# A change to a kernel

A Trainium2 kernel in raw Bass. Each change is traced through the code before it is run; then its result is given, and at the end why.

## The inputs

From the reference program:

~~~python
D_MODEL = 1024
BATCH = 1
SEQ = 256
DEPTH = 4
N_MIXERS = 3
FOX_HEADS = 16
FOX_HEAD_DIM = D_MODEL // FOX_HEADS
Q_BLOCK = 128
S5_GROUP = 16
S5_GROUPS = D_MODEL // S5_GROUP
S5_STATE = 64
SCAN_CHUNK = 128
POOL_WINDOWS = (2, 4, 8, 16)
POOL_GROUP = D_MODEL // len(POOL_WINDOWS)
D_FF = ((8 * D_MODEL + 3 * 256 - 1) // (3 * 256)) * 256
DN_ALPHA = (2.0 * DEPTH) ** 0.25
DN_BETA = (8.0 * DEPTH) ** -0.25
LN_EPS = 1e-5
N_FOX = (DEPTH + 2) // 3
N_S5 = (DEPTH + 1) // 3
N_POOL = DEPTH // 3
kernel_name = "fox_s5_pool_interleaved_deepnorm"
_drawn_inputs = setup_inputs
def setup_inputs(seed: int = 0) -> dict:
    key = jax.random.key(seed)
    ks = jax.random.split(key, 32)
    f32 = jnp.float32
    def nrm(k, shape, sc):
        return jax.random.normal(k, shape, f32) * sc
    d = D_MODEL
    a_im_base = math.pi * jnp.arange(S5_STATE, dtype=f32)
    return {
        "x": nrm(ks[0], (BATCH, SEQ, d), 1.0),
        "ln_g": 1.0 + nrm(ks[1], (DEPTH, 2, d), 0.02),
        "ln_b": nrm(ks[2], (DEPTH, 2, d), 0.02),
        "fox_w_qkv": nrm(ks[3], (N_FOX, d, 3 * d), d ** -0.5),
        "fox_w_f": nrm(ks[4], (N_FOX, d, FOX_HEADS), 0.1 * d ** -0.5),
        "fox_b_f": jax.random.uniform(ks[5], (N_FOX, FOX_HEADS), f32, 1.0, 6.0),
        "fox_w_o": nrm(ks[6], (N_FOX, d, d), DN_BETA * d ** -0.5),
        "s5_w_in": nrm(ks[7], (N_S5, d, d), d ** -0.5),
        "s5_a_re": -0.5 + nrm(ks[8], (N_S5, S5_GROUPS, S5_STATE), 0.01),
        "s5_a_im": a_im_base + nrm(ks[9], (N_S5, S5_GROUPS, S5_STATE), 0.01),
        "s5_log_dt": jax.random.uniform(ks[10], (N_S5, S5_GROUPS), f32, math.log(1e-3), math.log(1e-1)),
        "s5_b_re": nrm(ks[11], (N_S5, S5_GROUPS, S5_STATE, S5_GROUP), (2 * S5_GROUP) ** -0.5),
        "s5_b_im": nrm(ks[12], (N_S5, S5_GROUPS, S5_STATE, S5_GROUP), (2 * S5_GROUP) ** -0.5),
        "s5_c_re": nrm(ks[13], (N_S5, S5_GROUPS, S5_GROUP, S5_STATE), S5_STATE ** -0.5),
        "s5_c_im": nrm(ks[14], (N_S5, S5_GROUPS, S5_GROUP, S5_STATE), S5_STATE ** -0.5),
        "s5_d": nrm(ks[15], (N_S5, d), 1.0),
        "s5_w_glu": nrm(ks[16], (N_S5, d, 2 * d), DN_BETA * d ** -0.5),
        "s5_b_glu": nrm(ks[17], (N_S5, 2 * d), 0.02),
        "pool_w_in": nrm(ks[18], (N_POOL, d, d), d ** -0.5),
        "pool_w_grp": nrm(ks[19], (N_POOL, len(POOL_WINDOWS), POOL_GROUP, POOL_GROUP), POOL_GROUP ** -0.5),
        "pool_scale": 1.0 + nrm(ks[20], (N_POOL, d), 0.02),
        "pool_w_out": nrm(ks[21], (N_POOL, d, d), DN_BETA * d ** -0.5),
        "ffn_w1": nrm(ks[22], (DEPTH, d, D_FF), d ** -0.5),
        "ffn_w3": nrm(ks[23], (DEPTH, d, D_FF), d ** -0.5),
        "ffn_w2": nrm(ks[24], (DEPTH, D_FF, d), DN_BETA * D_FF ** -0.5),
    }
def setup_inputs(seed=0):
    import zlib
    import numpy as np
    out = dict(_drawn_inputs(seed))
    spreads = {}
    factors = {'fox_w_f': 37.087,
     's5_a_re': 64.0,
     's5_a_im': 64.0,
     's5_log_dt': 64.0,
     's5_b_re': 64.0,
     's5_b_im': 64.0,
     's5_c_re': 64.0,
     's5_c_im': 64.0,
     's5_b_glu': 28.294,
     'pool_scale': 76.324}
    for name, (base, spread) in spreads.items():
        noise = np.random.default_rng([zlib.crc32(name.encode()), seed]).standard_normal(out[name].shape)
        drawn = base * np.exp(spread * noise) if base else spread * noise
        out[name] = __import__('jax').numpy.asarray(drawn.astype(out[name].dtype))
    for name, factor in factors.items():
        out[name] = (out[name] * factor).astype(out[name].dtype)
    return out
~~~

## The kernel

This version passes the check below. Parts that the changes do not touch are left out, as marked.

~~~python
from contextlib import ExitStack
import numpy as np
import concourse.bass as bass
from concourse import mybir
F32 = mybir.dt.float32
F32R = mybir.dt.float32r
I32 = mybir.dt.int32
ALU = mybir.AluOpType
ACT = mybir.ActivationFunctionType
AX_X = mybir.AxisListType.X
P = 128
SEQ = 256
D = 1024
KC = D // P
TM = SEQ // P
HALF = 512
DEPTH = 4
D_FF = 2816
FCH = D_FF // P
HEADS, HD = 16, 64
PAIRS = HEADS // 2
GROUPS, GC, ST = 64, 16, 64
# ... lines 23 to 25 left out
ALPHA = (2.0 * DEPTH) ** 0.25
# ... lines 27 to 29 left out
SPL = 3
T_FOX = KC + 2 * PAIRS + KC
T_S5 = KC + 2 * KC
T_POOL = KC + 2 + KC
T_FFN = 3 * FCH
MIXERS = ("fox", "s5", "pool", "fox")
MIX_TILES = {"fox": T_FOX, "s5": T_S5, "pool": T_POOL}
# ... lines 37 to 48 left out
TWO_PI = (6.28125, 0.0019350051879882812, 3.019916e-07)
MAGIC = 12582912.0
# ... lines 51 to 65 left out
def build(nc, t, layers=DEPTH, last_ffn=True):
# ... lines 67 to 72 left out
    n_ln = 2 * layers
    with ExitStack() as ctx:
        def sb(name, shape, dt=F32):
            return ctx.enter_context(nc.sbuf_tensor(name, shape, dt))
        def sem(name):
            return ctx.enter_context(nc.semaphore(name))
        bank = [ctx.enter_context(nc.psum_tensor(f"bank{i}", [P, HALF], F32)) for i in range(8)]
        cst = sb("cst", [P, C_N])
        raw = sb("raw", [P, RAW, D])
        whi = sb("whi", [P, SPL, D], F32R)
        wlo = sb("wlo", [P, SPL, D], F32R)
        x_tm = sb("x_tm", [P, TM, D])
        xhi = sb("xhi", [P, KC, SEQ], F32R)
        xlo = sb("xlo", [P, KC, SEQ], F32R)
        silu = sb("silu", [P, SEQ])
        hval = sb("hval", [P, SEQ])
        hhi = sb("hhi", [P, 2, SEQ], F32R)
        hlo = sb("hlo", [P, 2, SEQ], F32R)
        ln_col = sb("ln_col", [P, 2, 2 * DEPTH, KC])
        stats = sb("stats", [P, TM, 2, 6])
# ... lines 93 to 98 stand in the diff
        bf = sb("bf", [HEADS, 2])
# ... lines 100 to 108 left out
        ohi, olo = overlay(("ohi", [P, KC, SEQ], F32R), ("olo", [P, KC, SEQ], F32R))
        cosT, sinT = overlay(("cosT", [P, GROUPS, NBLK], F32), ("sinT", [P, GROUPS, NBLK], F32))
        sb("held", [P, 2 * KC * SEQ])
        qa, ka, vt, sc, pT, zg, ones = overlay(
            ("qa", [KQ, HEADS, SEQ], F32), ("ka", [KQ, HEADS, SEQ], F32), ("vt", [P, TM, D], F32),
            ("sc", [P, 2, 3 * P], F32), ("pT", [P, 2, 3 * P], F32), ("zg", [HEADS, 4, SEQ], F32), ("ones", [HEADS, SEQ], F32))
# ... lines 115 to 118 left out
        res = slot[0][:, :].rearrange("p (m d) -> p m d", m=TM)
        xval = slot[4][:, :].rearrange("p (b c) -> p b c", b=4)
        gb = slot[2][:, :].rearrange("p (k d) -> p k d", k=2)
        raw_landed = [sem(f"raw_landed{i}") for i in range(RAW)]
        w_hi, w_lo, w_used = sem("w_hi"), sem("w_lo"), sem("w_used")
# ... lines 124 to 131 stand in the diff
        dve_own, act_own, pool_own = sem("dve_own"), sem("act_own"), sem("pool_own")
        stored = sem("stored")
        gate_ps, gate_z, gate_l, ka_rows, qa_rows = sem("gate_ps"), sem("gate_z"), sem("gate_l"), sem("ka_rows"), sem("qa_rows")
        v_sb, q_sb, k_sb = sem("v_sb"), sem("q_sb"), sem("k_sb")
        s_ps, s_sb, e_sb, p_sb = sem("s_ps"), sem("s_sb"), sem("e_sb"), sem("p_sb")
        pT_ps, pT_sb, o_ps, ohi_sb, olo_sb = sem("pT_ps"), sem("pT_sb"), sem("o_ps"), sem("ohi_sb"), sem("olo_sb")
        prm_act, prm_dve = sem("prm_act"), sem("prm_dve")
# ... lines 139 to 146 left out
        glu_ps, sig_sb, glu_sb = sem("glu_ps"), sem("sig_sb"), sem("glu_sb")
# ... lines 148 to 190 left out
        def _(pool):
# ... lines 192 to 199 left out
            def step(ins):
                own[0] += 1
                ins.then_inc(pool_own, 1)
                pool.wait_ge(pool_own, own[0])
# ... lines 204 to 214 left out
                def r(i, n=1):
                    return slot[0][:, i * G:(i + n) * G]
# ... lines 217 to 282 left out
            for l in range(layers):
# ... lines 284 to 293 left out
                for k in range(2):
# ... lines 295 to 298 left out
                    for q in range(2):
                        pool.dma_start(gb[:, q, :], t["ln_row"][q, n].partition_broadcast(P)).then_inc(gb_landed, 16)
                    if n == 1 and layers > 1:
                        s5_tables()
                    pool.wait_ge(gb_landed, 32 * (n + 1))
# ... lines 304 to 310 stand in the diff
        @block.scalar
        def _(act):
            nxt = [0]
            own = [0]
            def step(ins):
                own[0] += 1
                ins.then_inc(act_own, 1)
                act.wait_ge(act_own, own[0])
            def hi(c, k=0):
                act.wait_ge(raw_landed[c % RAW], 16 * (c // RAW + 1) + 16 * k)
                if c >= SPL:
                    act.wait_ge(w_used, c - SPL + 1 + RAW * k)
                nc.scalar.activation(whi[:, c % SPL, :], raw[:, c % RAW, :], ACT.Copy).then_inc(w_hi, 1)
            def hi_to(c):
# ... lines 325 to 340 stand in the diff
                E0 = FCH * l
                def chunk(c, k=0, dc=0):
                    t0 = T0 + 3 * c
# ... lines 344 to 357 left out
                act.wait_ge(w_used, T0 + 3 * c)
                nc.scalar.activation(silu[:, :], bank[4][:, 0:SEQ], ACT.Silu).then_inc(silu_ready, 1)
# ... lines 360 to 366 stand in the diff
                act.wait_ge(gate_z, f + 1)
                step(nc.scalar.activation(zg[:, 2, :], zg[:, 1, :], ACT.Exp, scale=-1.0))
# ... lines 369 to 374 stand in the diff
                E1 = PAIRS * f
                E2 = HEADS * f
                for j in range(PAIRS + 2):
# ... lines 378 to 391 left out
                    if 1 <= j <= PAIRS:
                        for s in range(2):
# ... lines 394 to 396 left out
                            nc.scalar.activation(sc[:, s, P:3 * P], sc[:, s, P:3 * P], ACT.Exp, scale=0.125,
                                                 bias=smx[:, s, 3:4], accum_out=smx[:, s, 5:6]).then_inc(e_sb, 1)
# ... lines 399 to 405 stand in the diff
                for c in range(KC):
                    hi_to(T0 + c + 2)
                    act.wait_ge(wb_ps, 2 * c + 1)
                    nc.scalar.copy(BT[:, 8 * c:8 * c + 4, :], bank[4 + (2 * c) % 4][:, :].rearrange("p (g n) -> p g n", g=4)).then_inc(bt_sb, 1)
# ... lines 410 to 447 left out
                for b in range(4):
                    act.wait_ge(yT_ps, b + 1)
# ... lines 450 to 456 stand in the diff
                        else:
                            act.wait_ge(w_used, T0 + KC + (j + 1) * KC)
                        nc.scalar.activation(slot[1][:, (2 * j + m) * HALF:(2 * j + m + 1) * HALF], bank[4 * j + 2 * m + 1][:, :], ACT.Sigmoid).then_inc(sig_sb, 1)
            def poolmix(l):
                T0 = starts[l]
                act.wait_ge(later_landed, 16 * len(LATER))
                act.wait_ge(pads_zero, 1)
                for c in range(KC):
                    hi_to(T0 + c + 2)
                    act.wait_ge(w_used, T0 + c + 1)
# ... lines 467 to 474 left out
                for c in range(2):
                    hi_to(T0 + KC + c + 2)
                    for e in range(4):
                        q = 4 * c + e
                        if e < 3:
                            act.wait_ge(pg_ps, 3 * c + e + 1)
# ... lines 481 to 494 stand in the diff
                kind = MIXERS[l]
# ... lines 496 to 498 left out
                elif kind == "s5":
# ... lines 500 to 512 stand in the diff
            own = [0]
            V = nc.vector
            def step(ins):
                own[0] += 1
                ins.then_inc(dve_own, 1)
                dve.wait_ge(dve_own, own[0])
            def lo(c, k=0):
                dve.wait_ge(w_hi, c + 1 + RAW * k)
                V.tensor_tensor(wlo[:, c % SPL, :], raw[:, c % RAW, :], whi[:, c % SPL, :].bitcast(F32), ALU.subtract).then_inc(w_lo, 1)
            def lo_to(c):
# ... lines 523 to 576 stand in the diff
                def gate(c, k=0):
                    dve.wait_ge(silu_ready, E0 + c + 1 + 2 * k)
                    dve.wait_ge(w_used, T0 + 3 * c + (1 if c else 2) + RAW * k)
# ... lines 580 to 595 left out
                chunk(FCH - 2)
# ... lines 597 to 609 stand in the diff
                step(V.memset(ones[:, :], 1.0))
                dve.wait_ge(gate_l, f + 1)
                step(V.scalar_tensor_tensor(zg[:, 1, :], zg[:, 2, :], 8.0, zg[:, 3, :], ALU.mult, ALU.add))
                step(V.tensor_tensor_scan(zg[:, 0, :], ones[:, :], zg[:, 1, :], 0.0, ALU.mult, ALU.add))
# ... lines 614 to 619 stand in the diff
                for j in range(PAIRS + 2):
# ... lines 621 to 643 left out
                            V.tensor_scalar(smx[:, s, 2:4], smx[:, s, 0:2], -0.125, None, ALU.mult).then_inc(s_sb, 1)
# ... lines 645 to 651 stand in the diff
                step(V.tensor_scalar(a, a, MAGIC, None, ALU.subtract))
                step(V.tensor_scalar(a, a, -127.0, 128.0, ALU.max, ALU.min))
                step(V.scalar_tensor_tensor(b, a, -LN2_HI, x, ALU.mult, ALU.add))
                step(V.scalar_tensor_tensor(b, a, -LN2_LO, b, ALU.mult, ALU.add))
                step(V.tensor_scalar(ci.bitcast(I32), a, 127.0, float(1 << 23), ALU.add, ALU.mult))
                step(V.tensor_scalar(y, b, EXP_C[0], None, ALU.mult))
                for cf in EXP_C[1:] + [1.0]:
                    step(V.scalar_tensor_tensor(y, y, cf, b, ALU.add, ALU.mult))
                step(V.tensor_scalar(y, y, 1.0, None, ALU.add))
                step(V.tensor_tensor(y, y, ci, ALU.mult))
            def cmul(yr, yi, ar, ai, br, bi, t1, t2):
                step(V.tensor_tensor(t1, ar, br, ALU.mult))
                step(V.tensor_tensor(t2, ai, bi, ALU.mult))
                step(V.tensor_tensor(yr, t1, t2, ALU.subtract))
# ... lines 666 to 693 stand in the diff
                    lo_to(T0 + c + 2)
                    dve.wait_ge(wb_ps, 2 * c + 2)
                    V.tensor_copy(BT[:, 8 * c + 4:8 * c + 8, :], bank[5 + (2 * c) % 4][:, :].rearrange("p (g n) -> p g n", g=4)).then_inc(bt_sb2, 1)
                dve.wait_ge(x_ready, TM * 2 * l)
# ... lines 698 to 700 left out
                def r(i):
                    return slot[4][:, i * G:(i + 1) * G]
# ... lines 703 to 745 left out
                for j in range(4):
# ... lines 747 to 750 left out
                    V.tensor_tensor(Hs[:, q, 1:NBLK], rot[:, q, 0:NBLK - 1], tmp0[:, q, 0:NBLK - 1], ALU.add).then_inc(hs_sb, 1)
                dve.wait_ge(y_ps, 4)
                step(V.memset(ones_row, 1.0))
                for b in range(4):
# ... lines 755 to 768 stand in the diff
                dve.wait_ge(pads_zero, 1)
# ... lines 770 to 794 left out
                V.tensor_tensor(olo[:, c - 1, :], slot[3][:, ((c - 1) % 2) * SEQ:((c - 1) % 2 + 1) * SEQ], ohi[:, c - 1, :].bitcast(F32), ALU.subtract).then_inc(plo_sb, 1)
                for c in range(2):
                    lo_to(T0 + KC + c + 2)
                    for e in range(4):
# ... lines 799 to 836 stand in the diff
                    ins = mm(dst, wl, bhi[:, kc, :], start=False, stop=(i == len(chunks) - 1))
                return ins
            def tm(c, a_hi, a_lo, banks, first, last, done=None):
                s = c % SPL
                for m in range(TM):
                    cols = slice(m * P, (m + 1) * P)
                    for j in range(2):
                        mm(banks[2 * m + j][:, :], a_hi[:, cols], whi[:, s, j * HALF:(j + 1) * HALF], start=first, stop=False)
                    for j in range(2):
                        mm(banks[2 * m + j][:, :], a_hi[:, cols], wlo[:, s, j * HALF:(j + 1) * HALF], start=False, stop=False)
                    for j in range(2):
                        ins = mm(banks[2 * m + j][:, :], a_lo[:, cols], whi[:, s, j * HALF:(j + 1) * HALF], start=False, stop=last)
# ... lines 849 to 870 stand in the diff
                acc = bank[0:4]
                def up(c, k=0, first=False):
                    t0 = T0 + (3 * c - 1 if not first else 0)
# ... lines 874 to 893 stand in the diff
                down(0, first=True)
                up(2)
                down(1)
                with pe.Fori(0, (FCH - 4) // 2) as k:
                    up(3, k)
                    down(2, k)
# ... lines 900 to 918 stand in the diff
                        pe.wait_ge(w_lo, tq + 1)
# ... lines 920 to 950 left out
                    if j >= 2:
# ... lines 952 to 954 left out
                        for s in range(2):
# ... lines 956 to 959 left out
                            ins = mm(o[dst, P:SEQ], vt[:, 1, h * HD:(h + 1) * HD], pT[:, s, SEQ:3 * P], start=False, stop=True)
# ... lines 961 to 976 stand in the diff
                            pe.wait_ge((bt_sb, bt_sb2)[i], c - 1)
                        for g in range(4):
                            ins = nc.tensor.transpose(bank[4 + (2 * c + i) % 4][:, g * P:(g + 1) * P], BT[:, 8 * c + 4 * i + g, :], ident)
                        ins.then_inc(wb_ps, 1)
                pe.wait_ge(bt_sb, KC)
# ... lines 982 to 1033 left out
                    ins.then_inc(yT_ps, 1)
                T1 = T0 + KC
                pe.wait_ge(ylo_sb, 4)
                pe.wait_ge(bglu_landed, 16)
                for j in range(2):
                    banks = bank[4 * j:4 * j + 4]
                    for m in range(TM):
                        for v in range(2):
                            mm(banks[2 * m + v][:, :], ones_row, bglu[:, v * D + j * HALF:v * D + (j + 1) * HALF], start=True, stop=False)
                    for c in range(KC):
                        pe.wait_ge(w_lo, T1 + j * KC + c + 1)
                        def done(m, ins):
                            if m == 0:
                                ins.then_inc(glu_ps, 1)
                        ins = tm(T1 + j * KC + c, ohi[:, c, :], olo[:, c, :], banks, False, c == KC - 1, done if c == KC - 1 else None)
# ... lines 1049 to 1060 stand in the diff
                    pe.wait_ge(w_lo, T1 + c + 1)
                    for gl in range(2):
                        gi = 2 * c + gl
                        pe.wait_ge(plo_sb, 2 * gi + 2)
                        for e in range(2):
# ... lines 1066 to 1072 left out
                            else:
# ... lines 1074 to 1083 stand in the diff
            n = 0
# ... lines 1085 to 1101 left out
    def fm(a, c):
        tiles.append(a[:, c * P:(c + 1) * P].reshape(KC, P, P).transpose(1, 0, 2).reshape(P, D))
    def tm(a, kc):
        tiles.append(a[kc * P:(kc + 1) * P, :])
    seen = {"fox": 0, "s5": 0, "pool": 0}
    for l, kind in enumerate(MIXERS):
# ... lines 1108 to 1149 left out
    are, aim, ldt = w["s5_a_re"][0], w["s5_a_im"][0], w["s5_log_dt"][0]
    br, bi = w["s5_b_re"][0], w["s5_b_im"][0]
    cr, ci = (w[k][0].transpose(0, 2, 1) for k in ("s5_c_re", "s5_c_im"))
    ldt = np.broadcast_to(ldt[:, None], are.shape)
# ... lines 1154 to 1181 left out
~~~

## The check

Each version is built for the chip and then run in the instruction-level simulator with its race detector on. The run must end, and the outputs must be finite and agree with the reference within bounds. A version can fail by a data race, a semaphore race, a deadlock, NaN or inf, wrong values, a read of memory that it has not written, or a refusal by the build. The simulator fills memory that was never written with NaN and refuses most reads of bytes that still belong to an earlier tile.

## Change 1, to the kernel above

~~~diff
--- before.py
+++ after.py
@@ -93,6 +93,7 @@
         mv = sb("mv", [P, TM, 2])
         std = sb("std", [P, TM, 1])
         rstd = sb("rstd", [P, TM, 1])
+        nmr = sb("nmr", [P, 1])
         slot = [sb(f"slot{i}", [P, 2 * D]) for i in range(5)]
         smx = sb("smx", [P, 2, 8])
         wf = sb("wf", [P, 2, KC, HEADS])
@@ -124,8 +125,10 @@
         small_landed = sem("small_landed")
         later_landed, x_landed, bglu_landed = sem("later_landed"), sem("x_landed"), sem("bglu_landed")
         sub_done = sem("sub_done")
-        var_ready, std_ready, xn_ready = sem("var_ready"), sem("std_ready"), sem("xn_ready")
-        xnT_ready, xval_ready, xhi_ready, xT_ready = sem("xnT_ready"), sem("xval_ready"), sem("xhi_ready"), sem("xT_ready")
+        var_ready, std_ready, rstd_ready = sem("var_ready"), sem("std_ready"), sem("rstd_ready")
+        xn_ready = [sem("xn0_ready"), sem("xn1_ready")]
+        xval_ready = [sem("xval_dve"), sem("xval_act")]
+        xnT_ready, xhi_ready, xT_ready = sem("xnT_ready"), sem("xhi_ready"), sem("xT_ready")
         gb_landed, x_ready = sem("gb_landed"), sem("x_ready")
         silu_ready = sem("silu_ready")
         h_ready, hhi_ready, hlo_ready = sem("h_ready"), sem("hhi_ready"), sem("hlo_ready")
@@ -304,7 +307,7 @@
                     if n == n_ln - 1:
                         break
                     for m in range(TM):
-                        pool.wait_ge(xn_ready, TM * n + m + 1)
+                        pool.wait_ge(xn_ready[m], n + 1)
                         step(TT(x_tm[:, m, :], res[:, m, :], gb[:, 0, :], ALU.mult))
                         TT(x_tm[:, m, :], x_tm[:, m, :], gb[:, 1, :], ALU.add).then_inc(x_ready, 1)
                     n += 1
@@ -325,16 +328,31 @@
                 while nxt[0] <= min(c, n_tiles - 1):
                     hi(nxt[0])
                     nxt[0] += 1
-            def ln(n, nexttile):
+            def ln(n, ahead):
                 if n >= 0:
                     nc.scalar.preload_act_table(ACT.Sqrt)
                     for m in range(TM):
                         act.wait_ge(var_ready, TM * n + m + 1)
                         nc.scalar.activation(std[:, m, :], mv[:, m, 1:2], ACT.Sqrt, bias=cst[:, C_EPS:C_EPS + 1]).then_inc(std_ready, 1)
+                        if m == 0 and n < n_ln - 1:
+                            act.wait_ge(rstd_ready, n + 1)
+                            nc.scalar.activation(res[:, 0, :], res[:, 0, :], ACT.Identity, scale=rstd[:, 0, :], bias=nmr[:, :]).then_inc(xn_ready[0], 1)
                     if n == n_ln - 1:
                         return
+                hi_to(ahead)
                 for b in range(4):
-                    act.wait_ge(xval_ready, 4 * (n + 1) + b + 1)
+                    if b % 2:
+                        act.wait_ge(xnT_ready, 4 * (n + 1) + b + 1)
+                        for q in range(2):
+                            cols = slice(q * SEQ, (q + 1) * SEQ)
+                            k = 2 * b + q
+                            if n < 0:
+                                ins = nc.scalar.copy(xval[:, b, cols], bank[4 + b][:, cols])
+                            else:
+                                ins = nc.scalar.activation(xval[:, b, cols], bank[4 + b][:, cols], ACT.Identity,
+                                                           scale=ln_col[:, 0, n, k:k + 1], bias=ln_col[:, 1, n, k:k + 1])
+                        ins.then_inc(xval_ready[1], 1)
+                    act.wait_ge(xval_ready[b % 2], 2 * (n + 1) + b // 2 + 1)
                     nc.scalar.activation(xhi[:, 2 * b:2 * b + 2, :], xval[:, b, :].rearrange("p (k t) -> p k t", k=2), ACT.Copy).then_inc(xhi_ready, 1)
             def ffn(l):
                 T0 = starts[l] + MIX_TILES[MIXERS[l]]
@@ -360,7 +378,7 @@
                 act.wait_ge(h_ready, E0 + c + 1)
                 nc.scalar.activation(hhi[:, c % 2, :], hval[:, :], ACT.Copy).then_inc(hhi_ready, 1)
                 nxt[0] = T0 + T_FFN - 1
-                hi_to(T0 + T_FFN + 1)
+                hi_to(T0 + T_FFN)
             def fox(l, f):
                 T0 = starts[l]
                 hi_to(T0 + 2)
@@ -369,6 +387,9 @@
                 nc.scalar.activation(zg[:, 2, :], zg[:, 2, :], ACT.Ln, bias=1.0).then_inc(gate_l, 1)
                 for c in range(KC):
                     hi_to(T0 + c + 2)
+                if l == 0 and layers > 1:
+                    act.wait_ge(prm_dve, 1)
+                    nc.scalar.activation(slot[0][:, 6 * GROUPS:8 * GROUPS], slot[0][:, 4 * GROUPS:6 * GROUPS], ACT.Sin).then_inc(prm_act, 1)
                 for j in range(2):
                     act.wait_ge(w_used, T0 + KC)
                     nc.scalar.copy(vt[:, 0, j * HALF:(j + 1) * HALF], bank[j][:, :]).then_inc(v_sb, 1)
@@ -399,7 +420,7 @@
                     if j >= 2:
                         act.wait_ge(o_ps, E1 + j - 1)
                         nc.scalar.copy(ohi[:, j - 2, :], bank[2 + j % 2][:, 0:SEQ]).then_inc(ohi_sb, 1)
-                for c in range(KC):
+                for c in range(KC - 1):
                     hi_to(T0 + KC + 2 * PAIRS + c + 2)
             def s5(l):
                 T0 = starts[l]
@@ -450,7 +471,7 @@
                     nc.scalar.copy(ohi[:, 2 * b:2 * b + 2, :], bank[4 + b][:, :].rearrange("p (k t) -> p k t", k=2)).then_inc(yhi_sb, 1)
                 for j in range(2):
                     for c in range(KC):
-                        hi_to(T0 + KC + j * KC + c + 2)
+                        hi_to(min(T0 + KC + j * KC + c + 2, T0 + T_S5))
                     for m in range(TM):
                         if m == 0:
                             act.wait_ge(glu_ps, j + 1)
@@ -481,14 +502,10 @@
                         else:
                             act.wait_ge(w_used, T0 + KC + c + 1)
                         nc.scalar.activation(xhi[:, q, :], bank[4 + q % 4][:, 0:SEQ], ACT.Copy, scale=pscale[:, q:q + 1]).then_inc(zhi_sb, 1)
-                for c in range(KC):
+                for c in range(KC - 1):
                     hi_to(T0 + KC + 2 + c + 2)
             act.wait_ge(small_landed, 16 * len(FIRST))
-            if layers > 1:
-                act.wait_ge(prm_dve, 1)
-                nc.scalar.activation(slot[0][:, 6 * GROUPS:8 * GROUPS], slot[0][:, 4 * GROUPS:6 * GROUPS], ACT.Sin).then_inc(prm_act, 1)
-            hi_to(1)
-            ln(-1, 0)
+            ln(-1, 2)
             n = 0
             f = 0
             for l in range(layers):
@@ -500,13 +517,15 @@
                     s5(l)
                 else:
                     poolmix(l)
-                ln(n, 0)
+                end = starts[l] + MIX_TILES[kind]
+                ln(n, end + 1)
                 ffn(l)
-                ln(n + 1, 0)
+                ln(n + 1, end + T_FFN + 2)
                 n += 2
-            act.wait_ge(x_ready, 2 * (n_ln - 1) + TM)
-            act.dma_start(t["out"].rearrange("(m p) d -> p m d", m=TM), x_tm[:, :, :]).then_inc(stored, 16)
-            act.wait_ge(stored, 16)
+            for m in range(TM):
+                act.wait_ge(x_ready, TM * (n_ln - 1) + m + 1)
+                act.dma_start(t["out"][m * P:(m + 1) * P, :], x_tm[:, m, :]).then_inc(stored, 16)
+            act.wait_ge(stored, 16 * TM)
         @block.vector
         def _(dve):
             nxt = [0]
@@ -523,54 +542,67 @@
                 while nxt[0] <= min(c, n_tiles - 1):
                     lo(nxt[0])
                     nxt[0] += 1
-            def ln(n, last_tile=None, src=None):
+            def residual(n, m, j, src):
+                if n > 0 and j == 0:
+                    dve.wait_ge(x_ready, TM * (n - 1) + m + 1)
+                cols = slice(j * HALF, (j + 1) * HALF)
+                step(V.scalar_tensor_tensor(res[:, m, cols], x_tm[:, m, cols], ALPHA, src, ALU.mult, ALU.add))
+                return V.bn_stats(stats[:, m, j, :], res[:, m, cols])
+            def mean_rstd(n, m):
+                dve.wait_ge(std_ready, TM * n + m + 1)
+                step(V.reciprocal(rstd[:, m, :], std[:, m, :]))
+            def ln(n, ahead, last_tile=None, glu=None):
                 if n >= 0:
-                    in_psum = src is None
-                    if in_psum:
-                        src = lambda m, j: bank[2 * m + j][:, :]
                     if n == 0 and layers > 1:
                         dve.wait_ge(lam_ready, 1)
                     for m in range(TM):
-                        if n > 0:
-                            dve.wait_ge(x_ready, TM * (n - 1) + m + 1)
-                        if n == 0:
-                            dve.wait_ge(x_landed, 16)
-                        if in_psum and m == 0:
-                            dve.wait_ge(sub_done, n + (1 if n < 2 else 0))
-                        if in_psum and m == 1:
-                            dve.wait_ge(w_used, last_tile + 1)
                         for j in range(2):
-                            cols = slice(j * HALF, (j + 1) * HALF)
-                            step(V.scalar_tensor_tensor(res[:, m, cols], x_tm[:, m, cols], ALPHA, src(m, j), ALU.mult, ALU.add))
-                            ins = V.bn_stats(stats[:, m, j, :], res[:, m, cols])
+                            if glu is None:
+                                b = 2 * m + j
+                                if b < 3:
+                                    dve.wait_ge(sub_done, 3 * (n - (1 if n > 2 else 0)) + b + 1)
+                                else:
+                                    dve.wait_ge(w_used, last_tile + 1)
+                                ins = residual(n, m, j, bank[b][:, :])
+                            elif j == 1:
+                                ins = residual(n, m, j, glu(m, j))
+                            if m == 1 and j == 0 and n < n_ln - 1:
+                                mean_rstd(n, 0)
+                                V.tensor_scalar(nmr[:, :], mv[:, 0, 0:1], rstd[:, 0, :], -1.0, ALU.mult, ALU.mult).then_inc(rstd_ready, 1)
                         step(ins)
                         V.bn_aggr(mv[:, m, :], stats[:, m, :, :]).then_inc(var_ready, 1)
-                    for m in range(TM):
-                        dve.wait_ge(std_ready, TM * n + m + 1)
-                        step(V.reciprocal(rstd[:, m, :], std[:, m, :]))
-                        V.tensor_scalar(res[:, m, :], res[:, m, :], mv[:, m, 0:1], rstd[:, m, :], ALU.subtract, ALU.mult).then_inc(xn_ready, 1)
                     if n == n_ln - 1:
                         dve.wait_ge(gb_landed, 32 * n_ln)
                         for m in range(TM):
-                            dve.wait_ge(xn_ready, TM * n + m + 1)
-                            step(V.tensor_tensor(x_tm[:, m, :], res[:, m, :], gb[:, 0, :], ALU.mult))
-                            V.tensor_tensor(x_tm[:, m, :], x_tm[:, m, :], gb[:, 1, :], ALU.add).then_inc(x_ready, 1)
+                            dve.wait_ge(var_ready, TM * n + m + 1)
+                            step(V.scalar_tensor_tensor(x_tm[:, m, :], res[:, m, :], mv[:, m, 0:1], gb[:, 0, :], ALU.subtract, ALU.mult))
+                            mean_rstd(n, m)
+                            V.scalar_tensor_tensor(x_tm[:, m, :], x_tm[:, m, :], rstd[:, m, :], gb[:, 1, :], ALU.mult, ALU.add).then_inc(x_ready, 1)
                         return
+                    mean_rstd(n, 1)
+                    V.tensor_scalar(res[:, 1, :], res[:, 1, :], mv[:, 1, 0:1], rstd[:, 1, :], ALU.subtract, ALU.mult).then_inc(xn_ready[1], 1)
+                lo_to(ahead)
                 if n == 1 and layers > 1:
                     dve.wait_ge(tables, 1)
-                for b in range(4):
+                def x_lo(b):
+                    dve.wait_ge(xval_ready[b % 2], 2 * (n + 1) + b // 2 + 1)
+                    dve.wait_ge(xhi_ready, 4 * (n + 1) + b + 1)
+                    V.tensor_tensor(xlo[:, 2 * b:2 * b + 2, :], xval[:, b, :].rearrange("p (k t) -> p k t", k=2),
+                                    xhi[:, 2 * b:2 * b + 2, :].bitcast(F32), ALU.subtract).then_inc(xT_ready, 1)
+                for b in (0, 2):
                     dve.wait_ge(xnT_ready, 4 * (n + 1) + b + 1)
                     if n < 0:
-                        V.tensor_copy(xval[:, b, :], bank[4 + b][:, :]).then_inc(xval_ready, 1)
+                        V.tensor_copy(xval[:, b, :], bank[4 + b][:, :]).then_inc(xval_ready[0], 1)
                     else:
                         for q in range(2):
                             cols = slice(q * SEQ, (q + 1) * SEQ)
                             ins = V.tensor_scalar(xval[:, b, cols], bank[4 + b][:, cols], ln_col[:, 0, n, 2 * b + q:2 * b + q + 1],
                                                   ln_col[:, 1, n, 2 * b + q:2 * b + q + 1], ALU.mult, ALU.add)
-                        ins.then_inc(xval_ready, 1)
-                    dve.wait_ge(xhi_ready, 4 * (n + 1) + b + 1)
-                    V.tensor_tensor(xlo[:, 2 * b:2 * b + 2, :], xval[:, b, :].rearrange("p (k t) -> p k t", k=2),
-                                    xhi[:, 2 * b:2 * b + 2, :].bitcast(F32), ALU.subtract).then_inc(xT_ready, 1)
+                        ins.then_inc(xval_ready[0], 1)
+                    if b == 0:
+                        x_lo(0)
+                for b in (1, 2, 3):
+                    x_lo(b)
             def ffn(l):
                 T0 = starts[l] + MIX_TILES[MIXERS[l]]
                 E0 = FCH * l
@@ -597,13 +629,13 @@
                 gate(FCH - 1)
                 gate_lo(FCH - 1)
                 nxt[0] = T0 + T_FFN - 1
-                lo_to(T0 + T_FFN + 1)
+                lo_to(T0 + T_FFN)
             def fox(l, f):
                 T0 = starts[l]
                 E1, E2 = PAIRS * f, HEADS * f
                 lo_to(T0 + 2)
                 dve.wait_ge(gate_ps, f + 1)
-                step(V.tensor_scalar(zg[:, 0, :], bank[7][0:HEADS, 0:SEQ], bf[:, f:f + 1], None, ALU.add))
+                step(V.tensor_scalar(zg[:, 0, :], bank[3][0:HEADS, 0:SEQ], bf[:, f:f + 1], None, ALU.add))
                 step(V.tensor_scalar(zg[:, 3, :], zg[:, 0, :], -1.0, None, ALU.mult))
                 V.tensor_tensor(zg[:, 1, :], zg[:, 0, :], zg[:, 3, :], ALU.max).then_inc(gate_z, 1)
                 step(V.tensor_scalar(zg[:, 3, :], zg[:, 3, :], 0.0, 8.0, ALU.max, ALU.mult))
@@ -614,6 +646,8 @@
                 V.tensor_copy(ka[HD:KQ, :, :], zg[:, 0, :].unsqueeze(1).to_broadcast([HEADS, HEADS, SEQ])).then_inc(ka_rows, 1)
                 for c in range(KC):
                     lo_to(T0 + c + 2)
+                    if l == 0 and layers > 1:
+                        s5_angles(c)
                 dve.wait_ge(w_used, T0 + KC)
                 for j in range(2):
                     V.tensor_copy(vt[:, 1, j * HALF:(j + 1) * HALF], bank[2 + j][:, :]).then_inc(v_sb, 1)
@@ -645,7 +679,7 @@
                     if j >= 2:
                         dve.wait_ge(ohi_sb, E1 + j - 1)
                         V.tensor_tensor(olo[:, j - 2, :], bank[2 + j % 2][:, 0:SEQ], ohi[:, j - 2, :].bitcast(F32), ALU.subtract).then_inc(olo_sb, 1)
-                for c in range(KC):
+                for c in range(KC - 1):
                     lo_to(T0 + KC + 2 * PAIRS + c + 2)
             def vexp(y, x, a, b, ci):
                 step(V.tensor_scalar(a, x, 1.4426950408889634, MAGIC, ALU.mult, ALU.add))
@@ -666,28 +700,34 @@
                 step(V.tensor_tensor(t1, ar, bi, ALU.mult))
                 step(V.tensor_tensor(t2, ai, br, ALU.mult))
                 step(V.tensor_tensor(yi, t1, t2, ALU.add))
-            def s5_angles():
+            def s5_angles(part):
                 def r(i, n=1):
                     return slot[0][:, i * GROUPS:(i + n) * GROUPS]
                 ar, ai, ldt = prm[:, 0, :], prm[:, 1, :], prm[:, 2, :]
                 dt, th, den, t1, mag, t2 = r(0), r(1), r(2), r(3), r(8), r(10)
-                vexp(dt, ldt, t1, t2, r(9))
-                step(V.tensor_tensor(th, ai, dt, ALU.mult))
-                step(V.tensor_tensor(r(11), ar, dt, ALU.mult))
-                vexp(mag, r(11), t1, t2, r(9))
-                step(V.tensor_scalar(t1, th, 1.0 / (2 * np.pi), MAGIC, ALU.mult, ALU.add))
-                step(V.tensor_scalar(t1, t1, MAGIC, None, ALU.subtract))
-                for cpart in TWO_PI:
-                    step(V.scalar_tensor_tensor(th, t1, -cpart, th, ALU.mult, ALU.add))
-                step(V.tensor_scalar(r(4), th, np.pi, -np.pi, ALU.min, ALU.max))
-                step(V.tensor_scalar(t1, r(4), np.pi / 2, -2 * np.pi, ALU.is_gt, ALU.mult))
-                step(V.scalar_tensor_tensor(t2, r(4), np.pi / 2, t1, ALU.add, ALU.add))
-                step(V.tensor_scalar(r(5), t2, np.pi, -np.pi, ALU.min, ALU.max))
-                step(V.tensor_tensor(t1, ar, ar, ALU.mult))
-                step(V.tensor_tensor(t2, ai, ai, ALU.mult))
-                step(V.tensor_tensor(t1, t1, t2, ALU.add))
-                V.reciprocal(den, t1).then_inc(prm_dve, 1)
-            def s5(l):
+                if part == 0:
+                    vexp(dt, ldt, t1, t2, r(9))
+                if part == 1:
+                    step(V.tensor_tensor(th, ai, dt, ALU.mult))
+                    step(V.tensor_tensor(r(11), ar, dt, ALU.mult))
+                if part == 2:
+                    vexp(mag, r(11), t1, t2, r(9))
+                if part == 3:
+                    step(V.tensor_scalar(t1, th, 1.0 / (2 * np.pi), MAGIC, ALU.mult, ALU.add))
+                    step(V.tensor_scalar(t1, t1, MAGIC, None, ALU.subtract))
+                    for cpart in TWO_PI:
+                        step(V.scalar_tensor_tensor(th, t1, -cpart, th, ALU.mult, ALU.add))
+                    step(V.tensor_scalar(r(4), th, np.pi, -np.pi, ALU.min, ALU.max))
+                if part == 4:
+                    step(V.tensor_scalar(t1, r(4), np.pi / 2, -2 * np.pi, ALU.is_gt, ALU.mult))
+                    step(V.scalar_tensor_tensor(t2, r(4), np.pi / 2, t1, ALU.add, ALU.add))
+                    step(V.tensor_scalar(r(5), t2, np.pi, -np.pi, ALU.min, ALU.max))
+                if part == 5:
+                    step(V.tensor_tensor(t1, ar, ar, ALU.mult))
+                    step(V.tensor_tensor(t2, ai, ai, ALU.mult))
+                    step(V.tensor_tensor(t1, t1, t2, ALU.add))
+                    V.reciprocal(den, t1).then_inc(prm_dve, 1)
+            def s5(l, n):
                 T0 = starts[l]
                 G = GROUPS
                 for c in range(KC):
@@ -755,14 +795,18 @@
                     dve.wait_ge(yhi_sb, b + 1)
                     V.tensor_tensor(olo[:, 2 * b:2 * b + 2, :], bank[4 + b][:, :].rearrange("p (k t) -> p k t", k=2),
                                     ohi[:, 2 * b:2 * b + 2, :].bitcast(F32), ALU.subtract).then_inc(ylo_sb, 1)
+                def glu(m, j):
+                    dve.wait_ge(sig_sb, 2 * j + m + 1)
+                    q = slice((2 * j + m) * HALF, (2 * j + m + 1) * HALF)
+                    step(V.tensor_tensor(slot[3][:, q], bank[4 * j + 2 * m][:, :], slot[1][:, q], ALU.mult))
+                    return slot[3][:, q]
                 for j in range(2):
                     for c in range(KC):
-                        lo_to(T0 + KC + j * KC + c + 2)
+                        lo_to(min(T0 + KC + j * KC + c + 2, T0 + T_S5))
                     for m in range(TM):
-                        dve.wait_ge(sig_sb, 2 * j + m + 1)
-                        q = slice((2 * j + m) * HALF, (2 * j + m + 1) * HALF)
-                        ins = V.tensor_tensor(slot[3][:, q], bank[4 * j + 2 * m][:, :], slot[1][:, q], ALU.mult)
-                        step(ins)
+                        if j == 0:
+                            residual(n, m, 0, glu(m, 0))
+                return glu
             def poolmix(l):
                 T0 = starts[l]
                 V.memset(slot[1][:, 0:6 * 272], 0.0).then_inc(pads_zero, 1)
@@ -799,38 +843,39 @@
                         q = 4 * c + e
                         dve.wait_ge(zhi_sb, q + 1)
                         V.scalar_tensor_tensor(xlo[:, q, :], bank[4 + q % 4][:, 0:SEQ], pscale[:, q:q + 1], xhi[:, q, :].bitcast(F32), ALU.mult, ALU.subtract).then_inc(zlo_sb, 1)
-                for c in range(KC):
+                for c in range(KC - 1):
                     lo_to(T0 + KC + 2 + c + 2)
             dve.wait_ge(small_landed, 16 * len(FIRST))
-            if layers > 1:
-                s5_angles()
-            lo_to(1)
-            ln(-1)
+            ln(-1, 2)
             n = 0
             f = 0
             for l in range(layers):
                 kind = MIXERS[l]
-                src = None
+                glu = None
                 if kind == "fox":
                     fox(l, f)
                     f += 1
                 elif kind == "s5":
-                    s5(l)
-                    src = lambda m, j: slot[3][:, (2 * j + m) * HALF:(2 * j + m + 1) * HALF]
+                    glu = s5(l, n)
                 else:
                     poolmix(l)
-                ln(n, starts[l] + MIX_TILES[kind] - 1, src)
+                end = starts[l] + MIX_TILES[kind]
+                ln(n, end + 1, end - 1, glu)
                 ffn(l)
-                ln(n + 1, starts[l] + MIX_TILES[kind] + T_FFN - 1)
+                ln(n + 1, end + T_FFN + 2, end + T_FFN - 1)
                 n += 2
         @block.tensor
         def _(pe):
             mm = nc.tensor.matmul
-            def fm(c, k, dst, bhi, blo, chunks=None, w_at=None, last=True):
+            def x_split(n, kc):
+                if n is not None and kc % 2 == 0:
+                    pe.wait_ge(xT_ready, 4 * n + kc // 2 + 1)
+            def fm(c, k, dst, bhi, blo, chunks=None, w_at=None, n=None):
                 chunks = list(range(KC)) if chunks is None else chunks
                 w_at = (lambda i: slice(i * P, (i + 1) * P)) if w_at is None else w_at
                 s = c % SPL
                 for i, kc in enumerate(chunks):
+                    x_split(n, kc)
                     wh, wl = whi[:, s, w_at(i)], wlo[:, s, w_at(i)]
                     mm(dst, wh, bhi[:, kc, :], start=(i == 0), stop=False)
                     mm(dst, wh, blo[:, kc, :], start=False, stop=False)
@@ -849,22 +894,33 @@
                     if done is not None:
                         done(m, ins)
                 return ins
+            def tm_end(acts, ready):
+                ready(0)
+                for i, b in ((0, 0), (0, 1), (1, 0), (1, 1), (0, 2), (1, 2), (0, 3), (1, 3)):
+                    if (i, b) == (1, 0):
+                        ready(1)
+                    c, a_hi, a_lo = acts[i]
+                    m, s = b // 2, c % SPL
+                    cols, half = slice(m * P, (m + 1) * P), slice(b % 2 * HALF, (b % 2 + 1) * HALF)
+                    mm(bank[b][:, :], a_hi[:, cols], whi[:, s, half], start=False, stop=False)
+                    mm(bank[b][:, :], a_hi[:, cols], wlo[:, s, half], start=False, stop=False)
+                    ins = mm(bank[b][:, :], a_lo[:, cols], whi[:, s, half], start=False, stop=(i == 1))
+                    if b == 3:
+                        used(ins)
+                    elif i == 1:
+                        ins.then_inc(sub_done, 1)
             def used(ins):
                 ins.then_inc(w_used, 1)
             def lnT(n, src):
-                for b in range(4):
-                    for q in range(2):
-                        for m in range(TM):
-                            if b == 0 and q == 0 and n >= 0:
-                                pe.wait_ge(xn_ready, TM * n + m + 1)
+                for m in range(TM):
+                    if n >= 0:
+                        pe.wait_ge(xn_ready[m], n + 1)
+                    for b in range(4):
+                        for q in range(2):
                             ins = nc.tensor.transpose(bank[4 + b][:, q * SEQ + m * P:q * SEQ + (m + 1) * P],
                                                       src[:, m, (2 * b + q) * P:(2 * b + q + 1) * P], ident)
-                    ins.then_inc(xnT_ready, 1)
-            def sub(n):
-                def done(m, ins):
-                    if m == 0:
-                        ins.then_inc(sub_done, 1)
-                return done
+                        if m == TM - 1:
+                            ins.then_inc(xnT_ready, 1)
             def ffn(l, n):
                 T0 = starts[l] + MIX_TILES[MIXERS[l]]
                 E0 = FCH * l
@@ -874,20 +930,18 @@
                     pe.wait_ge(w_lo, t0 + 1 + RAW * k)
                     if E0 + c >= 1:
                         pe.wait_ge(silu_ready, E0 + c + 2 * k)
-                    if first:
-                        pe.wait_ge(xT_ready, 4 * (n + 1))
-                    ins = fm(t0, k, bank[4][:, 0:SEQ], xhi, xlo)
+                    ins = fm(t0, k, bank[4][:, 0:SEQ], xhi, xlo, n=n if first else None)
                     used(ins)
                     pe.wait_ge(w_lo, t0 + 2 + RAW * k)
                     if E0 + c >= 1:
                         pe.wait_ge(h_ready, E0 + c + 2 * k)
                     ins = fm(t0 + 1, k, bank[5][:, 0:SEQ], xhi, xlo)
                     used(ins)
-                def down(c, k=0, t=None, first=False, last=False):
-                    t = T0 + 3 * c + 4 if t is None else t
+                def down(c, k=0, first=False):
+                    t = T0 + 3 * c + 4
                     pe.wait_ge(w_lo, t + 1 + RAW * k)
                     pe.wait_ge(hlo_ready, E0 + c + 1 + 2 * k)
-                    ins = tm(t, hhi[:, c % 2, :], hlo[:, c % 2, :], acc, first, last, sub(n) if last else None)
+                    ins = tm(t, hhi[:, c % 2, :], hlo[:, c % 2, :], acc, first, False)
                     used(ins)
                 up(0, first=True)
                 up(1)
@@ -900,19 +954,27 @@
                     up(4, k)
                     down(3, k)
                 up(FCH - 1)
-                down(FCH - 2)
-                down(FCH - 1, t=T0 + T_FFN - 1, last=True)
+                t, h = T0 + T_FFN - 2, FCH - 2
+                def ready(i):
+                    pe.wait_ge(w_lo, t + i + 1)
+                    pe.wait_ge(hlo_ready, E0 + h + i + 1)
+                tm_end([(t + i, hhi[:, (h + i) % 2, :], hlo[:, (h + i) % 2, :]) for i in range(2)], ready)
             def fox(l, f, n):
                 T0 = starts[l]
                 E1, E2 = PAIRS * f, HEADS * f
-                pe.wait_ge(xT_ready, 4 * (n + 1) )
                 for kc in range(KC):
-                    ins = mm(bank[7][0:HEADS, 0:SEQ], wf[:, f, kc, :], xval[:, kc // 2, (kc % 2) * SEQ:(kc % 2 + 1) * SEQ], start=(kc == 0), stop=(kc == KC - 1))
+                    b = kc // 2
+                    if kc % 2 == 0:
+                        pe.wait_ge(xval_ready[b % 2], 2 * n + b // 2 + 1)
+                    ins = mm(bank[3][0:HEADS, 0:SEQ], wf[:, f, kc, :], xval[:, kc // 2, (kc % 2) * SEQ:(kc % 2 + 1) * SEQ], start=(kc == 0), stop=(kc == KC - 1))
                 ins.then_inc(gate_ps, 1)
                 for c in range(KC):
                     pe.wait_ge(w_lo, T0 + c + 1)
-                    ins = tm(T0 + c, xhi[:, c, :], xlo[:, c, :], bank[0:4], c == 0, c == KC - 1)
-                    used(ins)
+                    x_split(n, c)
+                    def logits_read(m, ins):
+                        if m == 0:
+                            pe.wait_ge(gate_z, f + 1)
+                    used(tm(T0 + c, xhi[:, c, :], xlo[:, c, :], bank[0:4], c == 0, c == KC - 1, logits_read if c == 0 else None))
                 for j in range(PAIRS + 2):
                     tq = T0 + KC + 2 * j
                     if j < PAIRS:
@@ -961,16 +1023,17 @@
                         ins.then_inc(o_ps, 1)
                 T1 = T0 + KC + 2 * PAIRS
                 pe.wait_ge(olo_sb, E1 + PAIRS)
-                for c in range(KC):
+                for c in range(KC - 2):
                     pe.wait_ge(w_lo, T1 + c + 1)
-                    ins = tm(T1 + c, ohi[:, c, :], olo[:, c, :], bank[0:4], c == 0, c == KC - 1, sub(n) if c == KC - 1 else None)
-                    used(ins)
+                    used(tm(T1 + c, ohi[:, c, :], olo[:, c, :], bank[0:4], c == 0, False))
+                tm_end([(T1 + c, ohi[:, c, :], olo[:, c, :]) for c in (KC - 2, KC - 1)],
+                       lambda i: pe.wait_ge(w_lo, T1 + KC - 2 + i + 1))
             def s5(l, n):
                 T0 = starts[l]
-                pe.wait_ge(xT_ready, 4 * (n + 1))
                 pe.wait_ge(tables, 1)
                 for c in range(KC):
                     pe.wait_ge(w_lo, T0 + c + 1)
+                    x_split(n, c)
                     used(tm(T0 + c, xhi[:, c, :], xlo[:, c, :], bank[0:4], c == 0, c == KC - 1))
                     for i in range(2):
                         if c >= 2:
@@ -1049,12 +1112,11 @@
                         used(ins)
             def poolmix(l, n):
                 T0 = starts[l]
-                pe.wait_ge(xT_ready, 4 * (n + 1))
                 for c in range(KC):
                     pe.wait_ge(w_lo, T0 + c + 1)
                     if c >= 2:
                         pe.wait_ge(pu_sb, c - 1)
-                    ins = fm(T0 + c, 0, bank[c % 2][:, 0:SEQ], xhi, xlo)
+                    ins = fm(T0 + c, 0, bank[c % 2][:, 0:SEQ], xhi, xlo, n=n if c == 0 else None)
                     used(ins)
                 T1 = T0 + KC
                 for c in range(2):
@@ -1074,10 +1136,11 @@
                                 ins.then_inc(pg_ps, 1)
                 T2 = T1 + 2
                 pe.wait_ge(zlo_sb, KC)
-                for c in range(KC):
+                for c in range(KC - 2):
                     pe.wait_ge(w_lo, T2 + c + 1)
-                    ins = tm(T2 + c, xhi[:, c, :], xlo[:, c, :], bank[0:4], c == 0, c == KC - 1, sub(n) if c == KC - 1 else None)
-                    used(ins)
+                    used(tm(T2 + c, xhi[:, c, :], xlo[:, c, :], bank[0:4], c == 0, False))
+                tm_end([(T2 + c, xhi[:, c, :], xlo[:, c, :]) for c in (KC - 2, KC - 1)],
+                       lambda i: pe.wait_ge(w_lo, T2 + KC - 2 + i + 1))
             pe.wait_ge(small_landed, 16 * len(FIRST))
             pe.wait_ge(x_landed, 16)
             lnT(-1, x_tm)
~~~

### Trace

1. The hunks in order.
- Buffers: `nmr` [P,1] is new.
- Semaphores: `rstd_ready` is new; `xn_ready[0/1]` and `xval_ready[0/1]` replace single ones.
- Pool: waits `xn_ready[m]` at n+1.
- ACT `ln`: normalises `res[:, 0, :]`, prefetches weights to `ahead`, and evacuates banks 5 and 7 into `xval`.
- ACT prefetch bounds shrink by one; `Sin` moves into `fox`; the store becomes two DMAs.
- DVE: `residual`, `mean_rstd`, new `ln`; gate logits come from bank 3; `s5_angles` is cut into parts; `s5` returns `glu`.
- PE: `x_split`, `tm_end`, `lnT` with m outermost, logits in bank 3.

2. Prefetch counts. Does each phase still start with the same tiles? Fox used to reach T0+KC+2*PAIRS+7+2 = end+1. It now reaches end, and `ln(n, end + 1)` supplies end+1. S5 and pool match. After `ffn`, tile `end+T_FFN` is reached and `ln` adds two more. `hi(end+T_FFN+2)` waits `w_used` at end+T_FFN, which means all tiles so far, and the last `used` in `tm_end` reaches it. No cycle appears.

3. `tm_end` order: (0,0),(0,1),(1,0),(1,1),(0,2),(1,2),(0,3),(1,3). Tile 0 is marked used at (0,3), its last read, and tile 1 at (1,3). `sub_done` rises at banks 0, 1 and 2, so three per LN. DVE waits for 3*(n - (n>2)) + b + 1: n=0 gives 1..3, n=1 gives 4..6, and n=3 gives 7..9 because s5 at n=2 adds none. Bank 3 uses `w_used` at `last_tile + 1`. In `ffn`, t = T0+T_FFN-2 = T0+3*20+4, the old tile of `down(20)`. The counts agree.

4. Gate logits in bank 3. Does `tm` overwrite them before DVE reads? `logits_read` at m=0 makes PE wait `gate_z` at f+1 before m=1 writes banks 2 and 3. `gate_z` follows the stepped read of bank 3. In layer 3 the new logits wait `xval_ready[0]`, which DVE raises after its bank 3 residual read at n=5. Closed.

5. `s5_angles` inside fox. Parts 0 to 5 run at c=0..5 on DVE, and the ACT `Sin` waits `prm_dve` after its own prefetch to T0+9. ACT's prefetch needs `w_used` only up to T0+7. That needs DVE's low tiles up to T0+6, reached by c=4, before any wait on `Sin`. The first `res` write still waits `lam_ready`. Pool's part before that is left out, but no printed wait of DVE or ACT in this stretch depends on it.

6. Removed `x_landed` wait on DVE. Is `x_tm` loaded before the residual at n=0? PE waits `x_landed` before `lnT(-1)`, and DVE waits PE's later `sub_done`. Ordered.

7. Shared `xval`. ACT writes b=1 and b=3 without a wait on `tables` at n=1. Can it beat DVE's `tables` wait? In ACT's b=0 trip it first waits `xval_ready[0]` at 2*2+1 = 5, raised by DVE only after `dve.wait_ge(tables, 1)`. So ACT's writes follow the wait. For the high/low handshake, DVE does b=0, `x_lo(0)`, b=2, then `x_lo(1..3)`; ACT does b=0..3. No circular wait.

8. Normalisation of m=0. `nmr` = mv*rstd*-1 reads `rstd` after a step, and `mv` after `std_ready`, which followed `var_ready`. ACT then waits `rstd_ready` at n+1 and rewrites `res[:, 0, :]`. Both residual halves of m=0 and the final `bn_stats` were stepped before that. Operands are legal: SBUF tile with [P,1] scale and bias. The final LN skips this path on both engines (`n < n_ln - 1`).

9. PSUM behind the early m=0 transposes. `lnT` now waits only `xn_ready[0]` for m=0, then writes `bank[4 + b][:, q * SEQ + m * P:...]` for all of b=0..3: banks 4, 5, 6 and 7. `xn_ready[0]` follows `rstd_ready`, which DVE raises at m=1, j=0. The question is whether any bank 4..7 is still unread then.
- Fox and pool: the remaining DVE read is bank 3, which is not in that set. `ffn` also reads bank 3. Those close.
- S5 (n=2): the GLU uses `banks = bank[4 * j:4 * j + 4]`, so j=1 fills banks 4..7. `glu(m, 1)` reads `bank[4 * j + 2 * m]`: bank 4 for m=0 and bank 6 for m=1.

10. The DVE sequence at n=2:
 a. `s5` runs `residual(n, m, 0, glu(m, 0))` for m=0,1, reading banks 0 and 2.
 b. `ln`, m=0: j=0 is skipped; j=1 runs `glu(0, 1)`, reading bank 4; then `bn_aggr` raises `var_ready`.
 c. m=1, j=0: there is no residual, but `mean_rstd(n, 0)` and the `nmr` instruction run, and `rstd_ready` becomes 3.
 d. m=1, j=1: only now `glu(1, 1)` executes `V.tensor_tensor(slot[3][:, q], bank[4 * j + 2 * m][:, :], ...)`, reading all 512 columns of bank 6.
After (c), ACT passes `rstd_ready` at 3 and raises `xn_ready[0]` to 3. PE then transposes m=0 into banks 4, 5, 6 and 7, and at b=2 writes bank 6 columns 0..127 and 256..383.

11. Does something else order (d) with that write? Between the GLU matmuls and `lnT`, the only printed PE wait is `pe.wait_ge(xn_ready[m], n + 1)`. ACT's sigmoid reads of banks 5 and 7 precede its `xn_ready[0]` instruction on ACT's FIFO queue, so those close. DVE's bank 6 read has no signal PE waits on before m=1, where `xn_ready[1]` arrives too late. The removed form had `xn_ready` for m=0 only after both residual rows, so it covered this read. The Trainium skill's PSUM page says a TensorE write and a VectorE read in one bank and quadrant must be kept apart by a semaphore. Here both cover the same bytes on all 128 partitions.

12. Timing does not supply the order. DVE will probably issue (d) while ACT normalises 1024 columns, so the values may survive. The pair remains unordered for a race detector.

13. Remaining places. The store waits `x_ready` per m and then 32 on `stored`. The final in-place `x_tm` chain steps its first write and the reciprocal. `x_split(n, kc)` ends at 4n+4, the old bound. No fault there.

14. Forecast: the run gets through layer 0 and meets an unordered DVE read and PE write of PSUM bank 6 at the s5 layer norm, n=2. It holds on every schedule, since no printed wait links the two. A data race is the expected first failure.

Verdict before the run: it fails with a data race (chance of passing: 5 in 100).

### Result

The version failed with a data race.

~~~text
PsumBankConflict: PSUM bank conflict (core 0): PE WRITE(bank5) and the earlier Activation READ(bank5) both use PSUM bank 5, partitions 0-31, and nothing orders them: the earlier instruction is Activation instruction #247 and engine PE is only synchronized with Activation instructions through #245.
Prior Instruction I-809 : ACT Activation out=[dt.float32@slot4_set+768:[[2048, 128], [1, 256]]] in=[dt.float32@bank5_set+256:[[512, 128], [1, 256]], dt.float32@ln_col_set+75:[[128, 128], [1, 1]], dt.float32@ln_col_set+11:[[128, 128], [1, 1]], 0] func=ActivationFunctionType.Identity  update:S[xval_act]++1
Current Instruction I-4887 :  PE Matmult out=[dt.float32@bank5_set:[[512, 128], [1, 128]]] in=[dt.float32@cst_set:[[611, 128], [1, 128]], dt.float32@BT_set+512:[[8192, 128], [1, 128]]] start_tensor_calc=True stop_tensor_calc=True is_transpose=True tile_size=(128, 128) tile_position=(0, 0) 
~~~

## Trying a fix

PE's write of bank5 is the first `BT` transpose at c=0, i=1 of `s5` (`BT_set+512` is row 4). Activation #247 reads bank5 columns 256 to 511 with `ln_col` entry 11: n=1, b=1, q=1, raising `xval_act`. The change replaced the wait for all four blocks by `x_split(n, c)`; at c=0 it covers b=0 only, so bank 5 may be unread, and at c=1 banks 6 and 7 too. Each transpose into bank 4+b needs block b's `xT_ready` for c below 2; waiting there keeps the early matmuls. The `ffn`, `fox` and `poolmix` waits cover their banks. Steps 10 and 11 name a later, similar fault: `glu(1, 1)` reads bank 6 after `rstd_ready`. Computing it at j=0 moves that read ahead.

~~~diff
--- before.py
+++ after.py
@@ -565,6 +565,8 @@
                                     dve.wait_ge(w_used, last_tile + 1)
                                 ins = residual(n, m, j, bank[b][:, :])
-                            elif j == 1:
-                                ins = residual(n, m, j, glu(m, j))
+                            elif j == 0:
+                                src = glu(m, 1)
+                            else:
+                                ins = residual(n, m, j, src)
                             if m == 1 and j == 0 and n < n_ln - 1:
                                 mean_rstd(n, 0)
@@ -1039,4 +1041,6 @@
                         if c >= 2:
                             pe.wait_ge((bt_sb, bt_sb2)[i], c - 1)
+                        else:
+                            x_split(n, 4 * c + 2 * i)
                         for g in range(4):
                             ins = nc.tensor.transpose(bank[4 + (2 * c + i) % 4][:, g * P:(g + 1) * P], BT[:, 8 * c + 4 * i + g, :], ident)
~~~

The four added waits reach 4n+1 to 4n+4, each raised after the matching bank was read, and the last is the old bound, so no cycle follows. `glu(1, 1)` is stepped before `rstd_ready`, which orders bank 6 before `lnT`, and the `dve_own` counts stay in issue order. The remaining risk is a further fault in the later layers, which the first stop may have hidden, or in left-out lines. A pass is likely. Chance of passing: 80 in 100.

The patched version passed the check.

The run confirms that the two hunks together pass; neither was tested alone, so the bank 6 hunk is not proven, and no chip ran it. The patch cures the fault, with somewhat more order than the bank reads need: `xT_ready` also follows the `xhi` copy and the `xlo` subtraction. It gives up some overlap, since the c = 1 matmuls now queue behind the wait for b = 1, and those of c = 2 behind b = 3.

## Why change 1 failed

A wait stands for every access it follows. The passing kernel's `pe.wait_ge(xT_ready, 4 * (n + 1))` followed all four evacuations, so it protected the banks as well as the operands `xhi` and `xlo`. The Trainium skill's PSUM page says that two engines overlapping in one bank and quadrant raise `PSUM_COLLISION`, and that colliding reads mostly return wrong data. On a chip the c = 0 matmuls come between and may hide it; nothing guarantees that, so actual harm is not settled.

The trace in hindsight. The kind was right, but by another fault than the one reported. Step 13 let the real one go: "`x_split(n, kc)` ends at 4n+4, the old bound. No fault there." The last bound is the old one, but `s5` reuses the banks before reaching it. Step 14 is false on what is met first, "at the s5 layer norm, n=2": the conflict came at the start of `s5`, over reads of the layer norm at n = 1.

The bank 6 finding in steps 9 to 11 follows from the code, but the failing run stopped before it. The patched version takes it away by running `glu(1, 1)` before `rstd_ready`. The counts in step 3 hold, and step 11 names the removed `xn_ready` form correctly as the earlier protection.

To carry over. When a wait for a whole group of blocks is split into one wait per block, list every later access the old wait also covered, here the reuse of the evacuated PSUM banks, and not only the operand the new wait names.
